# Transformer block: latent and differential attention, gated feed-forward, gated per-layer embedding

A Trainium2 kernel in Tile, and a series of changes to it. Each change is traced through the code, then its result is given.

The kernel projects 512 tokens, in four tiles of 128, to latent and differential queries, keys and values, runs both attentions, adds the output projection to `x_sb`, then adds a gated feed-forward and a gated embedding term. Every projection by a weight matrix is `mm3`: operands are split into `hi` and `lo` parts and three matmuls accumulate in one PSUM bank. The PE instructions keep the printed order through `manual_schedule`, and generators such as `zd_units` and `wo_units` are advanced by `pump` so that their matmuls fall between attention steps. The Scalar engine does copies, activations and the `hi` casts; Vector and GpSimd do subtractions, norms and rotary products. Tiles share slots by tag (three `lg` banks, two `acc` banks, five `hi` and five `lo` weights, two `sq` buffers), and generated semaphores order each reader after its writer and each slot's next writer after its last reader.

## The inputs

The reference program's inputs, by name, type and shape:

~~~text
x: float32 [1, 512, 1024]
p: float32 [1, 1, 512, 256]
attn_norm_g: float32 [1, 1024]
w_in: float32 [1, 1024, 1952]
q_lat_norm_g: float32 [1, 256]
w_uq: float32 [1, 256, 768]
kv_lat_norm_g: float32 [1, 128]
w_ukv: float32 [1, 128, 1024]
mla_q_norm_g: float32 [1, 96]
mla_k_norm_g: float32 [1, 96]
diff_q_norm_g: float32 [1, 64]
diff_k_norm_g: float32 [1, 64]
lambda_q1: float32 [1, 64]
lambda_k1: float32 [1, 64]
lambda_q2: float32 [1, 64]
lambda_k2: float32 [1, 64]
diff_out_norm_g: float32 [1, 128]
rel_bias: float32 [32, 4]
w_out: float32 [1, 1024, 1024]
ffn_norm_g: float32 [1, 1024]
w_gate: float32 [1, 1024, 2816]
w_up: float32 [1, 1024, 2816]
conv_w: float32 [1, 3, 2816]
conv_b: float32 [1, 2816]
w_down: float32 [1, 2816, 1024]
ple_norm_g: float32 [1, 1024]
w_ple_gate: float32 [1, 1024, 1024]
w_ple_proj: float32 [1, 256, 1024]
~~~

## The kernel

This version passes the check below.

~~~python
import math
from contextlib import ExitStack
import numpy as np
import concourse.bass as bass
import concourse.tile as tile
from concourse import mybir
from concourse._compat import with_exitstack
from concourse.masks import make_identity
F32 = mybir.dt.float32
F32R = mybir.dt.float32r
I32 = mybir.dt.int32
AF = mybir.ActivationFunctionType
ALU = mybir.AluOpType
AX = mybir.AxisListType
PS = bass.MemoryType.PSUM
DR = bass.MemoryType.DRAM
P = 128
T = 512
NT = 4
D = 1024
NK = D // P
EPS = 1e-6
MASK = 1e30
H = 8
QK = 96
DH = 4
F = 2816
NF = F // P
LAM0 = 0.8 - 0.6 * math.exp(-0.3 * 0)
NR = 640
C_ATT = 0
C_QL = C_ATT + 8
C_KVL = C_QL + 2
C_GQ = C_KVL + 1
C_GK = C_GQ + 1
C_DGQ = C_GK + 1
C_DGK = C_DGQ + 1
C_OUT = C_DGK + 1
C_CW = C_OUT + 1
C_CB = C_CW + 3 * NF
NCOL = C_CB + NF
DOWN_GROUPS = (6, 6, 6, 4)
FILL_LAT = 5
FILL_LAT2 = 3
FILL_UP = 0
FILL_QK = 4
FILL_MLA7 = (0, 0, 0, 0)
FILL_MLA = (1, 1, 1, 2)
FILL_DIFF = ((1, 1, 1, 2),) * 2 + ((1, 1, 2, 2),) * 2
PM = 5
NW = 5
def _f32(ap):
    return ap.bitcast(F32)
@with_exitstack
def hybrid_block(ctx: ExitStack, tc: tile.TileContext, a: dict, out: bass.AP):
    nc = tc.nc
    V, S, G, TE = nc.vector, nc.scalar, nc.gpsimd, nc.tensor
    ctx.enter_context(tc.manual_schedule(engines={mybir.EngineType.PE}))
    sb = ctx.enter_context(tc.tile_pool(name="sb", bufs=1))
    sm = ctx.enter_context(tc.tile_pool(name="sm", bufs=2))
    pp_ = ctx.enter_context(tc.tile_pool(name="ps", bufs=1, space=PS))
    dram = ctx.enter_context(tc.tile_pool(name="scr", bufs=1, space=DR))
    def bank(tag, name):
        return pp_.tile([P, 512], F32, tag=tag, bufs={"acc": 2, "lg": 3, "tp": 2, "ob": 1}[tag], name=name)
    def tt(name, dtype=F32):
        return sb.tile([P, T], dtype, tag="tt", bufs=16, name=name)
    def sq_tile(name):
        return sb.tile([P, D], F32, tag="sq", bufs=2, name=name)
    def pm_tile(name):
        return sb.tile([P, T], F32, tag="pm", bufs=PM, name=name)
    def pt_tile(name):
        return sb.tile([P, T], F32, tag="pt", bufs=2, name=name)
    def xn_tile(name):
        return sb.tile([P, D], F32, tag="xn", bufs=4, name=name)
    def kv_tile(name, dtype=F32):
        return sb.tile([P, NT, H, 160], dtype, tag="kv", name=name)
    def th_tile(name):
        return sb.tile([P, T], F32R, tag="th", bufs=8, name=name), sb.tile([P, T], F32R, tag="tl", bufs=8, name=name + "l")
    def small(name, shape):
        return sb.tile(shape, F32, name=name)
    def load_raw(src, n, name):
        raw = sb.tile([P, 1024], F32, tag="raw", bufs=3, name=f"raw_{name}")
        nc.sync.dma_start(raw[:, :n], src)
        return raw
    def load_w(src, n, name, eng=None):
        raw = load_raw(src, n, name)
        hi = sb.tile([P, 1024], F32R, tag="hi", bufs=NW, name=f"hi_{name}")
        lo = sb.tile([P, 1024], F32R, tag="lo", bufs=NW, name=f"lo_{name}")
        S.copy(hi[:, :n], raw[:, :n])
        (eng or V).tensor_tensor(lo[:, :n], raw[:, :n], _f32(hi[:, :n]), op=ALU.subtract)
        return hi, lo
    def mm3(ps, blocks, first=True, last=True):
        n = len(blocks)
        for i, (xh, xl, wh, wl) in enumerate(blocks):
            TE.matmul(ps, xh, wh, start=first and i == 0, stop=False)
            TE.matmul(ps, xh, wl, start=False, stop=False)
            TE.matmul(ps, xl, wh, start=False, stop=last and i == n - 1)
    def rsqrt(y, m, n):
        V.tensor_scalar(y.bitcast(I32), m.bitcast(I32), -0.5, 0x5F3759DF, op0=ALU.mult, op1=ALU.add)
        if n == 1:
            t = sm.tile([P, 1], F32, tag="rs_1", name="rs_1")
            for c in (3.0, 12.0, 768.0):
                V.tensor_scalar(t, y, y, m, op0=ALU.mult, op1=ALU.mult)
                V.scalar_tensor_tensor(y, t, -c, y, op0=ALU.add, op1=ALU.mult)
            V.tensor_scalar(y, y, -1.0 / 8192, None, op0=ALU.mult)
            return
        g, t = (sm.tile([P, 64], F32, tag=f"rs_{i}", name=f"rs_{i}")[:, :n] for i in "gt")
        V.tensor_tensor(g, y, m, op=ALU.mult)
        for i in range(3):
            V.scalar_tensor_tensor(t, g, -0.5, y, op0=ALU.mult, op1=ALU.mult)
            V.scalar_tensor_tensor(y, t, 1.5, y, op0=ALU.add, op1=ALU.mult)
            if i < 2:
                V.scalar_tensor_tensor(g, t, 1.5, g, op0=ALU.add, op1=ALU.mult)
    def rms(y, ss, n, width):
        m = sm.tile([P, 64], F32, tag="rs_m", name="rs_m")[:, :n]
        V.tensor_scalar(m, ss, 1.0 / width, EPS, op0=ALU.mult, op1=ALU.add)
        rsqrt(y, m, n)
    def sumsq(x, out_, ss):
        V.tensor_tensor_reduce(out=out_, in0=x, in1=x, scale=1.0, scalar=0.0, op0=ALU.mult, op1=ALU.add, accum_out=ss)
    def split(h_, l_, src, col=None):
        if col is None:
            S.copy(h_, src)
            V.tensor_tensor(l_, src, _f32(h_), op=ALU.subtract)
        else:
            S.activation(h_, src, AF.Identity, scale=col)
            V.scalar_tensor_tensor(l_, src, col, _f32(h_), op0=ALU.mult, op1=ALU.subtract)
    tsl = [slice(t * P, (t + 1) * P) for t in range(NT)]
    cols = small("cols", [P, NCOL])
    nc.sync.dma_start(cols, a["cols"])
    xh, xl, wa = [], [], []
    for kq in range(4):
        raw = xn_tile(f"xT{kq}")
        nc.sync.dma_start(raw.rearrange("p (k t) -> p k t", t=T), a["xT"][2 * kq * P:(2 * kq + 2) * P, :].rearrange("(k p) t -> p k t", p=P))
        wa.append(load_w(a["w_a"][kq], 832, f"a{kq}"))
        for k in (2 * kq, 2 * kq + 1):
            h_, l_ = th_tile(f"xh{k}")
            split(h_, l_, raw[:, (k % 2) * T:(k % 2) * T + T], cols[:, C_ATT + k:C_ATT + k + 1])
            xh.append(h_)
            xl.append(l_)
    ident = small("ident", [P, P])
    make_identity(nc, ident)
    def xblocks(k0, k1, t, wh, wl, n):
        return [
            (xh[k][:, tsl[t]], xl[k][:, tsl[t]], wh[:, (k - k0) * n:(k - k0 + 1) * n], wl[:, (k - k0) * n:(k - k0 + 1) * n])
            for k in range(k0, k1)
        ]
    zps = [bank("acc" if t < 2 else "lg", f"zA{t}") for t in range(NT)]
    for kq in range(4):
        for t in range(NT):
            mm3(zps[t][:, :416], xblocks(2 * kq, 2 * kq + 2, t, *wa[kq], 416), kq == 0, kq == 3)
    ssx, rx = small("ssx", [P, NT]), small("rx", [P, NT])
    xq = kv_tile("xq").rearrange("p t h d -> p t (h d)")
    for t in range(NT):
        nc.sync.dma_start(xq[:, t, :D], a["x"][tsl[t], :])
        if t % 2:
            sumsq(xq[:, t, :D], xq[:, t, :D], ssx[:, t:t + 1])
        else:
            S.activation(xq[:, t, :D], xq[:, t, :D], AF.Square, accum_out=ssx[:, t:t + 1])
    rms(rx, ssx, NT, D)
    ssl, sskr, rl = small("ssl", [P, NT, 2]), small("sskr", [P, NT]), small("rl", [P, NT, 2])
    za = []
    for t in range(NT):
        z_ = tt(f"za{t}")[:, :416]
        S.activation(z_, zps[t][:, :416], AF.Identity, scale=rx[:, t:t + 1])
        za.append(z_)
        for c0, c1, ss in ((0, 256, ssl[:, t, 0:1]), (256, 384, ssl[:, t, 1:2]), (384, 416, sskr[:, t:t + 1])):
            sumsq(z_[:, c0:c1], pt_tile("jk")[:, :c1 - c0], ss)
    V.tensor_scalar(ssl[:, :, 0], ssl[:, :, 0], 0.5, None, op0=ALU.mult)
    rms(rl.rearrange("p t c -> p (t c)"), ssl.rearrange("p t c -> p (t c)"), 2 * NT, 128)
    for t in range(NT):
        V.tensor_scalar(za[t][:, :256], za[t][:, :256], rl[:, t, 0:1], None, op0=ALU.mult)
        V.tensor_scalar(za[t][:, 256:384], za[t][:, 256:384], rl[:, t, 1:2], None, op0=ALU.mult)
    zd = [[], [], []]
    ssd, rd = small("ssd", [P, 2, NT, 8]), small("rd", [P, 2, NT, 8])
    zw = [load_w(a["w_d"][0, kq], 1024, f"d0{kq}") for kq in range(2)]
    wuq, wukv = [[], []], []
    for k in range(2):
        raw = load_raw(a["w_uq"][k], 768, f"uq{k}")
        for c in range(2):
            h_, l_ = tt(f"uqh{k}{c}", F32R)[:, :384], tt(f"uql{k}{c}", F32R)[:, :384]
            split(h_, l_, raw[:, 384 * c:384 * c + 384])
            wuq[c].append((h_, l_))
    raw = load_raw(a["w_ukv"], 1024, "ukv")
    for c in range(2):
        h_, l_ = tt(f"ukvh{c}", F32R), tt(f"ukvl{c}", F32R)
        split(h_, l_, raw[:, 512 * c:512 * c + 512])
        wukv.append((h_, l_))
    def zd_out(c, t, ps):
        z_ = tt(f"zd{c}{t}")
        S.activation(z_, ps, AF.Identity, scale=rx[:, t:t + 1])
        zd[c].append(z_)
        if c < 2:
            sq = sq_tile("sq")[:, :T]
            G.tensor_tensor(sq, z_, z_, op=ALU.mult)
            V.reduce_sum(ssd[:, c, t, :], sq.rearrange("p (m d) -> p m d", d=64), axis=AX.X)
    def zd_norm(c):
        rms(rd[:, c].rearrange("p t m -> p (t m)"), ssd[:, c].rearrange("p t m -> p (t m)"), 8 * NT, 64)
        for t in range(NT):
            zv = zd[c][t].rearrange("p (m d) -> p m d", d=64)
            V.tensor_tensor(zv, zv, rd[:, c, t, :].unsqueeze(2).broadcast_to([P, 8, 64]), op=ALU.mult)
    def zd_units():
        for c in range(3):
            if c == 0:
                ps = [bank("acc" if t < 2 else "lg", f"zd{c}{t}") for t in range(NT)]
                for kq in range(4):
                    w = zw[kq] if kq < 2 else load_w(a["w_d"][c, kq], 1024, f"d{c}{kq}")
                    for t in range(NT):
                        mm3(ps[t], xblocks(2 * kq, 2 * kq + 2, t, *w, 512), kq == 0, kq == 3)
                        if kq == 3:
                            zd_out(c, t, ps[t])
                        yield
            else:
                ws = [load_w(a["w_d"][c, kq], 1024, f"d{c}{kq}", G) for kq in range(4)]
                for t in range(NT):
                    ps = bank("acc", f"zd{c}{t}")
                    for kq in range(4):
                        mm3(ps, xblocks(2 * kq, 2 * kq + 2, t, *ws[kq], 512), kq == 0, kq == 3)
                        if kq == 3:
                            zd_out(c, t, ps)
                        yield
            if c < 2:
                zd_norm(c)
    fill = [zd_units()]
    def pump(n=1):
        for _ in range(n):
            while fill:
                try:
                    next(fill[0])
                    break
                except StopIteration:
                    fill.pop(0)
    pump(FILL_LAT)
    st_ = sb.tile([P, NK, T], F32R, tag="st", name="st")
    st = [st_[:, i] for i in range(NK)]
    lat = []
    for b in range(3):
        ps = bank(("tp", "ob", "tp")[b], f"latT{b}")
        for t in range(NT):
            TE.transpose(ps[:, tsl[t]], za[t][:, b * P:(b + 1) * P], ident)
        split(st[2 * b], st[2 * b + 1], ps, cols[:, C_QL + b:C_QL + b + 1])
        lat.append((st[2 * b], st[2 * b + 1]))
    pump(FILL_LAT2)
    rows = small("rows", [P, 320])
    nc.scalar.dma_start(rows, a["rows"].partition_broadcast(P))
    rtab = small("rtab", [P, NT, 2, 16])
    nc.scalar.dma_start(rtab, a["rope"])
    rc, rs = {}, {}
    for i, w in enumerate(("k", "q")):
        g1 = rows[:, 32 - 32 * i:48 - 32 * i].unsqueeze(1).broadcast_to([P, NT, 16])
        g2 = rows[:, 48 - 32 * i:64 - 32 * i].unsqueeze(1).broadcast_to([P, NT, 16])
        c_, s_ = small(f"rc_{w}", [P, NT, 32]), small(f"rs_{w}", [P, NT, 32])
        G.tensor_tensor(c_[:, :, :16], rtab[:, :, 0, :], g1, op=ALU.mult)
        G.tensor_tensor(c_[:, :, 16:], rtab[:, :, 0, :], g2, op=ALU.mult)
        G.tensor_tensor(s_[:, :, :16], rtab[:, :, 1, :], g2, op=ALU.mult)
        G.tensor_scalar(s_[:, :, :16], s_[:, :, :16], -1.0, None, op0=ALU.mult)
        G.tensor_tensor(s_[:, :, 16:], rtab[:, :, 1, :], g1, op=ALU.mult)
        rc[w], rs[w] = c_, s_
    kr = []
    for t in range(NT):
        kr_ = small(f"kr{t}", [P, 32])
        tmp = sm.tile([P, 32], F32, tag="krt", name="krt")
        zr = za[t][:, 384:416]
        G.tensor_tensor(kr_, zr, rc["k"][:, t, :], op=ALU.mult)
        G.tensor_tensor(tmp[:, :16], zr[:, 16:], rs["k"][:, t, :16], op=ALU.mult)
        G.tensor_tensor(tmp[:, 16:], zr[:, :16], rs["k"][:, t, 16:], op=ALU.mult)
        G.tensor_tensor(kr_, kr_, tmp, op=ALU.add)
        kr.append(kr_)
    qcol = small("qcol", [P, 1])
    V.memset(qcol, QK ** -0.5)
    V.scalar_tensor_tensor(qcol[:64], cols[:64, C_GQ:C_GQ + 1], QK ** -0.5, cols[:64, C_GK:C_GK + 1], op0=ALU.mult, op1=ALU.mult)
    dcol = small("dcol", [P, 1])
    V.scalar_tensor_tensor(dcol, cols[:, C_DGQ:C_DGQ + 1], -(64 ** -0.5), cols[:, C_DGK:C_DGK + 1], op0=ALU.mult, op1=ALU.mult)
    ocol = small("ocol", [P, 1])
    V.tensor_scalar(ocol, cols[:, C_OUT:C_OUT + 1], 1.0 - LAM0, None, op0=ALU.mult)
    qn, kv = [], []
    kvb = kv_tile("kvb")
    ssq, rq = small("ssq", [P, 2, NT, H]), small("rq", [P, 2, NT, H])
    bc = lambda x, n: x.unsqueeze(1).broadcast_to([P, H, n])
    bl = lambda x, n: x.unsqueeze(2).broadcast_to([P, H, n])
    for t in range(NT):
        q_ = xn_tile(f"qn{t}")[:, :H * QK].rearrange("p (h d) -> p h d", d=QK)
        sq = sq_tile("sqq")[:, :H * QK].rearrange("p (h d) -> p h d", d=QK)
        for c in range(2):
            hs = slice(4 * c, 4 * c + 4)
            ps = bank("tp", f"uq{t}{c}")
            mm3(ps[:, :384], [(lat[k][0][:, tsl[t]], lat[k][1][:, tsl[t]], *wuq[c][k]) for k in range(2)])
            pv = ps[:, :384].rearrange("p (h d) -> p h d", d=QK)
            S.copy(q_[:, hs, :], pv)
            S.activation(sq[:, hs, :], pv, AF.Square)
        V.reduce_sum(ssq[:, 0, t], sq, axis=AX.X)
        rt = pm_tile("rt").rearrange("p (i h d) -> p i h d", i=2, d=32)
        tc_, ts_ = rt[:, 0], rt[:, 1]
        G.tensor_tensor(tc_, q_[:, :, 64:], bc(rc["q"][:, t, :], 32), op=ALU.mult)
        V.tensor_tensor(ts_[:, :, :16], q_[:, :, 80:], bc(rs["q"][:, t, :16], 16), op=ALU.mult)
        V.tensor_tensor(ts_[:, :, 16:], q_[:, :, 64:80], bc(rs["q"][:, t, 16:], 16), op=ALU.mult)
        G.tensor_tensor(q_[:, :, 64:], tc_, ts_, op=ALU.add)
        rms(rq[:, 0, t], ssq[:, 0, t], H, QK)
        V.tensor_tensor(q_, q_, bl(rq[:, 0, t], QK), op=ALU.mult)
        qn.append(q_)
        pump(FILL_UP)
    for t in range(NT):
        kv_ = kvb[:, t]
        sqk = sq_tile("sqk")[:, :H * 64].rearrange("p (h d) -> p h d", d=64)
        for c in range(2):
            hs = slice(4 * c, 4 * c + 4)
            ps = bank(("lg", "ob")[c], f"ukv{t}{c}")
            mm3(ps, [(lat[2][0][:, tsl[t]], lat[2][1][:, tsl[t]], *wukv[c])])
            pv = ps.rearrange("p (h d) -> p h d", d=P)
            S.activation(sqk[:, hs, :], pv[:, :, :64], AF.Square)
            S.copy(kv_[:, hs, :64], pv[:, :, :64])
            V.tensor_copy(kv_[:, hs, 96:], pv[:, :, 64:])
        V.reduce_sum(ssq[:, 1, t], sqk, axis=AX.X)
        V.tensor_scalar(ssq[:, 1, t], ssq[:, 1, t], sskr[:, t:t + 1], None, op0=ALU.add)
        rms(rq[:, 1, t], ssq[:, 1, t], H, QK)
        G.tensor_tensor(kv_[:, :, 64:96], bc(kr[t], 32), bl(rq[:, 1, t], 32), op=ALU.mult)
        (V if t == NT - 1 else G).tensor_tensor(kv_[:, :, :64], kv_[:, :, :64], bl(rq[:, 1, t], 64), op=ALU.mult)
        kv.append(kv_)
        pump(FILL_UP)
    lt, ld, nlam = small("lt", [P, 64]), small("ld", [P, 2]), small("nlam", [P, 1])
    for i in range(2):
        V.tensor_tensor(lt, rows[:, 64 + 128 * i:128 + 128 * i], rows[:, 128 + 128 * i:192 + 128 * i], op=ALU.mult)
        V.reduce_sum(ld[:, i:i + 1], lt, axis=AX.X)
    S.activation(ld, ld, AF.Exp)
    V.tensor_tensor(nlam, ld[:, 1:2], ld[:, 0:1], op=ALU.subtract)
    V.tensor_scalar(nlam, nlam, -LAM0, None, op0=ALU.add)
    pump(FILL_QK)
    QT = []
    mq, mk = pm_tile("mq"), pm_tile("mk")
    nc.sync.dma_start(mq[QK:100, :], a["maskq"])
    nc.sync.dma_start(mk[QK:100, :], a["maskk"])
    for i in range(2):
        qh_, kh_, ql_, kl_ = st[4 * i], st[4 * i + 1], st[4 * i + 2], st[4 * i + 3]
        V.tensor_copy(qh_[QK:100, :], mq[QK:100, :])
        V.tensor_copy(kh_[QK:100, :], mk[QK:100, :])
        QT.append((qh_, ql_, kh_, kl_))
    def probs_T(pm, t, name, on_act):
        ps = bank("tp", f"pT{name}")
        n = (t + 1) * P
        for j in range(t + 1):
            TE.transpose(ps[:, tsl[j]], pm[:, tsl[j]], ident)
        pt = pt_tile("pt")
        if on_act:
            S.copy(pt[:, :n], ps[:, :n])
        else:
            V.tensor_copy(pt[:, :n], ps[:, :n])
        return pt
    def mla_q(h):
        qh_, ql_, kh_, kl_ = QT[h % 2]
        ps = bank("tp", f"qT{h}")
        for t in range(NT):
            TE.transpose(ps[:QK, tsl[t]], qn[t][:, h, :], ident)
        split(qh_[:QK], ql_[:QK], ps[:QK], qcol[:QK])
    def mla_k(h):
        qh_, ql_, kh_, kl_ = QT[h % 2]
        ps = bank("tp", f"kT{h}")
        for t in range(NT):
            TE.transpose(ps[:QK, tsl[t]], kv[t][:, h, :QK], ident)
        split(kh_[:QK], kl_[:QK], ps[:QK])
    mla, ymn = {}, []
    def mla_logits(h, t):
        qh_, ql_, kh_, kl_ = QT[h % 2]
        n = (t + 1) * P
        if h % 2 == 0 and t == 0:
            mla["ssum", h // 2] = sm.tile([P, NT, 2], F32, tag="ssum", name="ssum")
        ps = bank("lg", f"ml{h}{t}")
        TE.matmul(ps[:, :n], qh_[:100, tsl[t]], kh_[:100, :n], start=True, stop=False)
        TE.matmul(ps[:, :n], qh_[:QK, tsl[t]], kl_[:QK, :n], start=False, stop=False)
        TE.matmul(ps[:, :n], ql_[:QK, tsl[t]], kh_[:QK, :n], start=False, stop=True)
        nm = sm.tile([P, 1], F32, tag="nm", bufs=4, name="nm")
        V.reduce_max(nm, ps[:, :n], axis=AX.X, negate=True)
        pm = pm_tile("pm")
        S.activation(pm[:, :n], ps[:, :n], AF.Exp, bias=nm, accum_out=mla["ssum", h // 2][:, t, h % 2:h % 2 + 1])
        mla["pm", h, t] = pm
    def mla_pv(h, t):
        hp, c = divmod(h, 2)
        if c == 0 and t == 0:
            mla["po"] = bank("ob", f"mo{hp}")
        po, pt = mla["po"], mla.pop(("pt", h, t))
        w = slice(t * P + 64 * c, t * P + 64 * c + 64)
        for j in range(t + 1):
            TE.matmul(po[:, w], pt[:, tsl[j]], kv[j][:, h, 96:], start=j == 0, stop=j == t)
        if c == 1 and t == NT - 1:
            rcp = sm.tile([P, NT, 2], F32, tag="rcp", name="rcp")
            V.reciprocal(rcp, mla["ssum", hp])
            yn = tt(f"ym{hp}")
            V.tensor_tensor(yn.rearrange("p (t d) -> p t d", d=64), po.rearrange("p (t d) -> p t d", d=64), rcp.rearrange("p t c -> p (t c)").unsqueeze(2).broadcast_to([P, 8, 64]), op=ALU.mult)
            ymn.append(yn)
    strips = []
    def bias_strip():
        oh = sq_tile("oh")[:32, :NR]
        nc.sync.dma_start(oh, a["onehot"])
        tab = small("tab", [32, DH])
        nc.sync.dma_start(tab, a["rel_bias"])
        vec1 = dram.tile([DH, NR], F32, name="vec1")
        vec2 = dram.tile([P, DH, NR], F32, name="vec2")
        vb = sq_tile("vb")[:DH, :NR]
        for c0, c1 in ((0, 512), (512, NR)):
            ps = bank("tp", "vec")
            TE.matmul(ps[:DH, :c1 - c0], tab, oh[:, c0:c1], start=True, stop=True)
            V.tensor_scalar(vb[:, c0:c1], ps[:DH, :c1 - c0], -1.0, None, op0=ALU.mult)
        nc.gpsimd.dma_start(vec1, vb)
        nc.gpsimd.dma_start(vec2, vec1.partition_broadcast(P))
        strip = sb.tile([P, DH, T], F32, tag="strip", name="strip")
        skew = bass.AP(vec2.tensor, vec2.offset + 127, [[DH * NR - 1, P], [NR, DH], [1, T]])
        nc.gpsimd.dma_start(strip, skew)
        V.memset(strip[:64, :, 448:], MASK)
        strips.append(strip)
    yh, yl = [None] * 8, [None] * 8
    def y_split(i, src, col, tag):
        ps = bank(tag, f"yT{i}")
        for t in range(NT):
            TE.transpose(ps[:, tsl[t]], src[:, tsl[t]], ident)
        yh[i], yl[i] = th_tile(f"yh{i}")
        split(yh[i], yl[i], ps, col)
    def yblocks(k0, k1, t, wh, wl):
        return [
            (yh[k][:, tsl[t]], yl[k][:, tsl[t]], wh[:, (k % 2) * 512:(k % 2) * 512 + 512], wl[:, (k % 2) * 512:(k % 2) * 512 + 512])
            for k in range(k0, k1)
        ]
    def add_x(t, dh, ps):
        xs = x_sb[t][:, dh * 512:dh * 512 + 512]
        V.tensor_tensor(xs, xs, ps, op=ALU.add)
    def wo_w(q, dh, eng=None):
        return load_w(a["w_out"][q // 2, q % 2, dh], 1024, f"o{q}{dh}", eng)
    wo2 = []
    def wo_units(qs, nt=NT):
        for dh in range(2):
            ws = [wo_w(q, dh, G) for q in qs]
            if nt < NT:
                wo2.append(ws[0])
            for t in range(nt):
                ps = bank("acc", f"o{qs[0]}{t}{dh}")
                for i, q in enumerate(qs):
                    mm3(ps, yblocks(2 * q, 2 * q + 2, t, *ws[i]), i == 0, i == len(qs) - 1)
                    if i == len(qs) - 1:
                        add_x(t, dh, ps)
                    yield
    df = {}
    def diff_T(h, c):
        ps = bank("tp", f"d{c}T{h}")
        for t in range(NT):
            TE.transpose(ps[:, tsl[t]], zd[c][t][:, h * P:(h + 1) * P], ident)
        h_, l_ = st[4 * (h % 2) + 2 * c], st[4 * (h % 2) + 2 * c + 1]
        split(h_, l_, ps, dcol if c == 0 else None)
        df["qk", h, c] = (h_, l_)
    def diff_logits(h, t):
        n = (t + 1) * P
        if t == 0:
            df["s0", h] = sm.tile([P, NT], F32, tag="s0", name="s0")
        s0 = df["s0", h][:, t:t + 1]
        (qh_, ql_), (kh_, kl_) = df["qk", h, 0], df["qk", h, 1]
        pms, s1 = [], sm.tile([P, 1], F32, tag="s1", bufs=4, name="s1")
        for m in range(2):
            r = slice(64 * m, 64 * m + 64)
            ps = bank("lg", f"dl{h}{t}{m}")
            mm3(ps[:, :n], [(qh_[r, tsl[t]], ql_[r, tsl[t]], kh_[r, :n], kl_[r, :n])])
            pm = pm_tile("pmd")
            nm = sm.tile([P, 1], F32, tag="nm", bufs=4, name="nmd")
            V.tensor_tensor_reduce(out=pm[:, :n], in0=ps[:, :n], in1=strips[0][:, h, T - n:], scale=1.0, scalar=3e38, op0=ALU.add, op1=ALU.min, accum_out=nm)
            S.activation(pm[:, :n], pm[:, :n], AF.Exp, bias=nm, scale=-1.0, accum_out=s0 if m == 0 else s1)
            pms.append(pm)
        cf = sm.tile([P, 1], F32, tag="cf", bufs=4, name="cf")
        V.reciprocal(cf, s1)
        V.scalar_tensor_tensor(cf, cf, nlam, s0, op0=ALU.mult, op1=ALU.mult)
        V.scalar_tensor_tensor(pms[0][:, :n], pms[1][:, :n], cf, pms[0][:, :n], op0=ALU.mult, op1=ALU.add)
        df["pm", h, t] = pms[0]
    def diff_pv(h, t):
        if t == 0:
            df["po"] = bank("ob", f"do{h}")
        po, pt = df["po"], df.pop(("pt", h, t))
        for j in range(t + 1):
            TE.matmul(po[:, tsl[t]], pt[:, tsl[j]], zd[2][j][:, h * P:(h + 1) * P], start=j == 0, stop=j == t)
        if t < NT - 1:
            return
        s0 = df["s0", h]
        yn = tt(f"yd{h}")
        sq = sq_tile("sqo")[:, :T]
        S.activation(sq, po, AF.Square)
        S.copy(yn, po)
        sso = sm.tile([P, NT], F32, tag="sso", name="sso")
        V.reduce_sum(sso, sq.rearrange("p (t d) -> p t d", d=P), axis=AX.X)
        mo, ro = sm.tile([P, NT], F32, tag="mo", name="mo"), sm.tile([P, NT], F32, tag="ro", name="ro")
        V.scalar_tensor_tensor(mo, s0, EPS, s0, op0=ALU.mult, op1=ALU.mult)
        V.scalar_tensor_tensor(mo, sso, 1.0 / P, mo, op0=ALU.mult, op1=ALU.add)
        rsqrt(ro, mo, NT)
        yv = yn.rearrange("p (t d) -> p t d", d=P)
        V.tensor_tensor(yv, yv, ro.unsqueeze(2).broadcast_to([P, NT, P]), op=ALU.mult)
        df["y", h] = yn
    dslots = [(h, t) for h in range(DH) for t in range(NT)]
    x_sb = []
    def load_x():
        for t in range(NT):
            x_sb.append(xn_tile(f"x{t}"))
            nc.sync.dma_start(x_sb[t], a["x"][tsl[t], :])
    last_mla = [
        lambda: diff_T(0, 0),
        lambda: diff_T(0, 1),
        lambda: (y_split(0, ymn[0], None, "acc"), y_split(1, ymn[1], None, "acc"), load_x()),
        lambda: y_split(2, ymn[2], None, "acc"),
    ]
    slots = [(h, t) for h in range(H) for t in range(NT)]
    mla_q(0)
    pump()
    mla_k(0)
    pump()
    mla_logits(0, 0)
    for i, (h, t) in enumerate(slots):
        if i + 1 < len(slots):
            mla_logits(*slots[i + 1])
        if h + 1 < H and t < 2:
            (mla_q, mla_k)[t](h + 1)
        pump(FILL_MLA[t] if h < H - 1 else FILL_MLA7[t])
        if i == 6:
            bias_strip()
        if h == H - 1:
            if t == 0:
                pump(100)
                fill.append(wo_units((0, 1)))
            last_mla[t]()
        mla["pt", h, t] = probs_T(mla.pop(("pm", h, t)), t, f"m{h}{t}", t % 2)
        if i:
            mla_pv(*slots[i - 1])
    diff_logits(0, 0)
    mla_pv(*slots[-1])
    y_split(3, ymn[3], None, "acc")
    diff_logits(0, 1)
    for i, (h, t) in enumerate(dslots):
        if i + 2 < len(dslots):
            diff_logits(*dslots[i + 2])
        if h + 1 < DH and t < 2:
            diff_T(h + 1, t)
        pump(FILL_DIFF[h][t])
        df["pt", h, t] = probs_T(df.pop(("pm", h, t)), t, f"d{h}{t}", True)
        if i:
            diff_pv(*dslots[i - 1])
        if h and t == 3:
            y_split(4 + h - 1, df["y", h - 1], ocol, "tp")
            if h == 2:
                fill.append(wo_units((2,), 2))
    pump()
    diff_pv(*dslots[-1])
    pump(100)
    gb = sb.tile([P, 2, D], F32, tag="strip", name="gb")
    nc.scalar.dma_start(gb, a["rows2"].partition_broadcast(P))
    wo3 = [wo_w(3, dh) for dh in range(2)]
    early = {}
    for t, dh in ((0, 0), (0, 1), (1, 0), (1, 1), (2, 0)):
        early[t, dh] = bank("acc" if t == 0 else "lg", f"o3{t}{dh}")
        if t < 2:
            mm3(early[t, dh], yblocks(6, 7, t, *wo3[dh]), True, False)
        else:
            mm3(early[t, dh], yblocks(4, 6, t, *wo2[dh]), True, False)
            mm3(early[t, dh], yblocks(6, 7, t, *wo3[dh]), False, False)
    y_split(7, df["y", 3], ocol, "tp")
    nss = {}
    def nsq(t, dh):
        if dh == 0:
            nss[t] = sm.tile([P, 2], F32, tag="nss", bufs=4, name="nss")
        S.activation(pt_tile("nsq"), x_sb[t][:, dh * 512:dh * 512 + 512], AF.Square, accum_out=nss[t][:, dh:dh + 1])
    def wo_last(t):
        for dh in range(2):
            if (t, dh) in early:
                ps = early[t, dh]
                mm3(ps, yblocks(7, 8, t, *wo3[dh]), False, True)
            else:
                ps = bank("acc", f"o3{t}{dh}")
                mm3(ps, yblocks(4, 6, t, *wo2[dh]), True, False)
                mm3(ps, yblocks(6, 8, t, *wo3[dh]), False, True)
            add_x(t, dh, ps)
            nsq(t, dh)
    def norm(t, g_):
        ss, r = sm.tile([P, 1], F32, tag="ss1", name="ss1"), sm.tile([P, 1], F32, tag="r1", name="r1")
        V.tensor_tensor(ss, nss[t][:, 0:1], nss[t][:, 1:2], op=ALU.add)
        rms(r, ss, 1, D)
        xn = sq_tile("xn_")
        for b in range(2):
            c = slice(512 * b, 512 * b + 512)
            V.scalar_tensor_tensor(xn[:, c], x_sb[t][:, c], r, g_[:, c], op0=ALU.mult, op1=ALU.mult)
        return xn
    def norm_T(t, xn, hh, hl):
        for b in range(2):
            ps = bank("tp" if b else "ob", f"hT{t}{b}")
            for k in range(4):
                kk = 4 * b + k
                TE.transpose(ps[:, tsl[k]], xn[:, kk * P:(kk + 1) * P], ident)
            split(hh[:, 4 * b:4 * b + 4, tsl[t]], hl[:, 4 * b:4 * b + 4, tsl[t]], ps.rearrange("p (k t) -> p k t", t=P))
    h2h = sb.tile([P, NK, T], F32R, tag="st", name="h2h")
    h2l = kv_tile("h2l", F32R).rearrange("p t h d -> p (t h d)")[:, :NK * T].rearrange("p (k t) -> p k t", t=T)
    ah, al = {}, {}
    def gu_w(f):
        return [load_w(a[w][f], 1024, f"{w[2]}{f}", G if f < 2 else V) for w in ("w_gate", "w_up")]
    def gu_mm(w, ps, c0, c1):
        mm3(ps[:, c0:c1], [(w[0][:, tsl_k[k]], w[1][:, tsl_k[k]], h2h[:, k, c0:c1], h2l[:, k, c0:c1]) for k in range(NK)])
    tsl_k = [slice(k * P, (k + 1) * P) for k in range(NK)]
    def gu_post(f, pg_, pu):
        cv, av = pm_tile("cv"), pm_tile("av")
        cw = [cols[:, C_CW + j * NF + f:C_CW + j * NF + f + 1] for j in range(3)]
        S.activation(cv, pg_, AF.Identity, bias=cols[:, C_CB + f:C_CB + f + 1], scale=cw[2])
        V.scalar_tensor_tensor(cv[:, 1:], pg_[:, :T - 1], cw[1], cv[:, 1:], op0=ALU.mult, op1=ALU.add)
        V.scalar_tensor_tensor(cv[:, 2:], pg_[:, :T - 2], cw[0], cv[:, 2:], op0=ALU.mult, op1=ALU.add)
        S.activation(cv, cv, AF.Silu)
        V.tensor_tensor(av, cv, pu, op=ALU.mult)
        ah[f], al[f] = th_tile(f"ah{f}") if f % 2 else (tt(f"ah{f}", F32R), tt(f"al{f}", F32R))
        split(ah[f], al[f], av)
    def gu_full(f):
        wg, wu = gu_w(f)
        pg_, pu = bank("acc", f"g{f}"), bank("lg", f"u{f}")
        gu_mm(wg, pg_, 0, T)
        gu_mm(wu, pu, 0, T)
        gu_post(f, pg_, pu)
    def down_w(f0, nf, dh):
        return [load_w(a["w_down"][f0 // 2 + i, dh], 1024, f"dn{f0}{dh}{i}") for i in range(nf // 2)]
    def down(f0, nf, dh, t, ws):
        ps = bank("tp", f"dn{f0}{dh}{t}")
        b_ = []
        for i in range(nf):
            wh, wl = ws[i // 2]
            w = slice((i % 2) * 512, (i % 2) * 512 + 512)
            b_.append((ah[f0 + i][:, tsl[t]], al[f0 + i][:, tsl[t]], wh[:, w], wl[:, w]))
        mm3(ps, b_)
        add_x(t, dh, ps)
    def down_all(f0, nf, dh):
        ws = down_w(f0, nf, dh)
        for t in range(NT):
            down(f0, nf, dh, t, ws)
    xn = {}
    wo_last(0)
    wo_last(1)
    xn[0] = norm(0, gb[:, 0])
    wo_last(2)
    xn[1] = norm(1, gb[:, 0])
    norm_T(0, xn[0], h2h, h2l)
    wo_last(3)
    norm_T(1, xn[1], h2h, h2l)
    xn[2] = norm(2, gb[:, 0])
    xn[3] = norm(3, gb[:, 0])
    fw, fb = {}, {}
    for f in range(2):
        fw[f], fb[f] = gu_w(f), (bank("acc", f"g{f}"), bank("lg", f"u{f}"))
        for i in range(2):
            gu_mm(fw[f][i], fb[f][i], 0, 256)
        norm_T(2 + f, xn[2 + f], h2h, h2l)
    for f in range(2):
        for i in range(2):
            gu_mm(fw[f][i], fb[f][i], 256, 512)
        gu_post(f, *fb[f])
    groups, f0 = [], 0
    for nf in DOWN_GROUPS:
        groups.append((f0, nf))
        f0 += nf
    done = 2
    for gi, (f0, nf) in enumerate(groups[:-1]):
        while done <= f0 + nf:
            gu_full(done)
            done += 1
        down_all(f0, nf, 0)
        if gi + 2 < len(groups):
            down_all(f0, nf, 1)
    while done < NF:
        gu_full(done)
        done += 1
    down_all(*groups[-2], 1)
    dw = [down_w(*groups[-1], dh) for dh in range(2)]
    praw = load_raw(a["pT"], 1024, "p")
    ptw = [th_tile(f"pt{k}") for k in range(2)]
    for k in range(2):
        split(*ptw[k], praw[:, k * T:k * T + T])
    h3h = sb.tile([P, NK, T], F32R, tag="st", name="h3h")
    h3l = kv_tile("h3l", F32R).rearrange("p t h d -> p (t h d)")[:, :NK * T].rearrange("p (k t) -> p k t", t=T)
    for t in range(NT):
        for dh in range(2):
            down(*groups[-1], dh, t, dw[dh])
            nsq(t, dh)
        if t > 1:
            norm_T(t - 2, xn[t - 2], h3h, h3l)
        xn[t] = norm(t, gb[:, 1])
    def ple_w(dh):
        wpp = load_w(a["w_pp"][dh], 1024, f"pp{dh}", G)
        return wpp, [load_w(a["w_pg"][kq, dh], 1024, f"pg{kq}{dh}") for kq in range(4)]
    def ple(t, dh, w, c0=0, c1=512):
        wpp, ws = w
        n = c1 - c0
        pp = bank("lg", f"pp{t}{dh}")
        mm3(pp[:, :n], [(ptw[k][0][:, tsl[t]], ptw[k][1][:, tsl[t]], wpp[0][:, k * 512 + c0:k * 512 + c1], wpp[1][:, k * 512 + c0:k * 512 + c1]) for k in range(2)])
        ps = bank("acc", f"pg{t}{dh}")
        b_ = []
        for k in range(NK):
            wh, wl = ws[k // 2]
            w_ = slice((k % 2) * 512 + c0, (k % 2) * 512 + c1)
            b_.append((h3h[:, k, tsl[t]], h3l[:, k, tsl[t]], wh[:, w_], wl[:, w_]))
        mm3(ps[:, :n], b_)
        sg, ot = pm_tile("sg")[:, :n], pm_tile("ot")[:, :n]
        S.activation(sg, ps[:, :n], AF.Sigmoid)
        V.tensor_tensor(sg, sg, pp[:, :n], op=ALU.mult)
        cs = slice(dh * 512 + c0, dh * 512 + c1)
        V.tensor_tensor(ot, x_sb[t][:, cs], sg, op=ALU.add)
        nc.sync.dma_start(out[0, tsl[t], cs], ot)
    w0 = ple_w(0)
    ple(0, 0, w0)
    norm_T(2, xn[2], h3h, h3l)
    ple(1, 0, w0)
    norm_T(3, xn[3], h3h, h3l)
    ple(2, 0, w0)
    ple(3, 0, w0)
    w1 = ple_w(1)
    for t in range(NT - 1):
        ple(t, 1, w1)
    ple(NT - 1, 1, w1, 0, 256)
    ple(NT - 1, 1, w1, 256, 512)
def _bucket(rel):
    import jax.numpy as jnp
    nb = 16
    n = np.abs(rel)
    nf = jnp.maximum(jnp.asarray(n, jnp.int32), 1).astype(jnp.float32)
    large = 8 + (jnp.log(nf / 8) / math.log(1024 / 8) * 8).astype(jnp.int32)
    large = np.minimum(np.asarray(large), nb - 1)
    return (rel > 0) * nb + np.where(n < 8, n, large)
def _constants():
    half = 16
    inv = (np.float32(10000.0) ** (-np.arange(half, dtype=np.float32) / np.float32(half))).astype(np.float32)
    ang = np.arange(T, dtype=np.float32)[:, None] * inv[None, :]
    tab = np.stack([np.cos(ang), np.sin(ang)], 1).astype(np.float32)
    rope = np.ascontiguousarray(tab.reshape(NT, P, 2, half).transpose(1, 0, 2, 3))
    rel = np.arange(NR) - 511
    onehot = np.zeros((32, NR), np.float32)
    onehot[_bucket(rel), np.arange(NR)] = 1.0
    maskq = np.zeros((NT, T), np.float32)
    maskk = np.zeros((NT, T), np.float32)
    for t in range(NT):
        maskq[t, t * P:t * P + 64] = 1.0
        maskk[t, t * P + 64:(t + 1) * P] = -MASK
    return {"rope": rope, "onehot": onehot, "maskq": maskq, "maskk": maskk}
def _tiles(w, kb, n):
    K, N = w.shape
    v = w.reshape(K // P // kb, kb, P, N // n, n).transpose(0, 3, 2, 1, 4)
    return np.ascontiguousarray(v.reshape(K // P // kb, N // n, P, kb * n))
def arrays(i):
    g = lambda n: np.asarray(i[n])[0]
    r = {}
    x = np.asarray(i["x"])[0]
    r["x"] = np.ascontiguousarray(x)
    r["xT"] = np.ascontiguousarray(x.T)
    r["pT"] = np.ascontiguousarray(np.asarray(i["p"])[0, 0].T.reshape(2, P, T).transpose(1, 0, 2).reshape(P, 2 * T))
    w = g("w_in")
    r["w_a"] = _tiles(w[:, :416], 2, 416)[:, 0]
    r["w_d"] = np.ascontiguousarray(_tiles(w[:, 416:], 2, 512).transpose(1, 0, 2, 3))
    r["w_uq"] = np.ascontiguousarray(g("w_uq").reshape(2, P, 768))
    r["w_ukv"] = np.ascontiguousarray(g("w_ukv"))
    r["w_out"] = _tiles(g("w_out"), 2, 512).reshape(2, 2, 2, P, 1024)
    r["w_gate"] = _tiles(g("w_gate"), 8, P)[0]
    r["w_up"] = _tiles(g("w_up"), 8, P)[0]
    r["w_down"] = _tiles(g("w_down"), 2, 512)
    r["w_pg"] = _tiles(g("w_ple_gate"), 2, 512)
    r["w_pp"] = _tiles(g("w_ple_proj"), 2, 512)[0]
    cols = np.zeros((P, NCOL), np.float32)
    cols[:, C_ATT:C_ATT + 8] = g("attn_norm_g").reshape(8, P).T
    cols[:, C_QL:C_QL + 2] = g("q_lat_norm_g").reshape(2, P).T
    cols[:, C_KVL] = g("kv_lat_norm_g")
    cols[:64, C_GQ] = g("mla_q_norm_g")[:64]
    cols[:64, C_GK] = g("mla_k_norm_g")[:64]
    for m in range(2):
        cols[64 * m:64 * m + 64, C_DGQ] = g("diff_q_norm_g")
        cols[64 * m:64 * m + 64, C_DGK] = g("diff_k_norm_g")
    cols[:, C_OUT] = g("diff_out_norm_g")
    for j in range(3):
        cols[:, C_CW + j * NF:C_CW + (j + 1) * NF] = g("conv_w")[j].reshape(NF, P).T
    cols[:, C_CB:C_CB + NF] = g("conv_b").reshape(NF, P).T
    r["cols"] = cols
    r["rows"] = np.concatenate([g("mla_q_norm_g")[64:], g("mla_k_norm_g")[64:], g("lambda_q1"), g("lambda_k1"), g("lambda_q2"), g("lambda_k2")])
    r["rows2"] = np.stack([g("ffn_norm_g"), g("ple_norm_g")])
    r["rel_bias"] = np.ascontiguousarray(np.asarray(i["rel_bias"]))
    r.update(_constants())
    return r
def kernel(**inputs):
    import concourse.bacc as _bacc
    from concourse.bass_utils import run_bass_kernel_spmd as _run
    nc = _bacc.Bacc("TRN2", target_bir_lowering=False, num_devices=1)
    arrs = arrays(inputs)
    aps = {k: nc.dram_tensor(f"in_{k}", v.shape, mybir.dt.from_np(v.dtype), kind="ExternalInput").ap() for k, v in arrs.items()}
    out = nc.dram_tensor("out_0", (1, T, D), F32, kind="ExternalOutput").ap()
    with tile.TileContext(nc) as tc:
        hybrid_block(tc, aps, out)
    r = _run(nc, [{f"in_{k}": v for k, v in arrs.items()}], core_ids=[0])
    return r.results[0]["out_0"]
~~~

## The check

Each version is built for the chip and then run in the instruction-level simulator with its race detector on. The run must end, and the outputs must be finite and agree with the reference within bounds. A version can fail by a data race (a PSUM bank conflict among them), a semaphore race, a deadlock, NaN or inf, wrong values, a read of memory that it has not written, or a refusal by the build. The simulator fills memory that was never written with NaN and refuses most reads of bytes that still belong to an earlier tile. Tile gives a tile its slot at its first write; tiles of one tag take their slots in the order in which the code first writes them, while other ready work may be reordered; a deadlock over slots is found when the kernel is built.

## Change 1, to the kernel above

~~~diff
--- before.py
+++ after.py
@@ -41,7 +41,6 @@
 NCOL = C_CB + NF
 DOWN_GROUPS = (6, 6, 6, 4)
 FILL_LAT = 5
-FILL_LAT2 = 3
 FILL_UP = 0
 FILL_QK = 4
 FILL_MLA7 = (0, 0, 0, 0)
@@ -239,7 +238,6 @@
             TE.transpose(ps[:, tsl[t]], za[t][:, b * P:(b + 1) * P], ident)
         split(st[2 * b], st[2 * b + 1], ps, cols[:, C_QL + b:C_QL + b + 1])
         lat.append((st[2 * b], st[2 * b + 1]))
-    pump(FILL_LAT2)
     rows = small("rows", [P, 320])
     nc.scalar.dma_start(rows, a["rows"].partition_broadcast(P))
     rtab = small("rtab", [P, NT, 2, 16])
@@ -274,11 +272,12 @@
     V.tensor_scalar(ocol, cols[:, C_OUT:C_OUT + 1], 1.0 - LAM0, None, op0=ALU.mult)
     qn, kv = [], []
     kvb = kv_tile("kvb")
-    ssq, rq = small("ssq", [P, 2, NT, H]), small("rq", [P, 2, NT, H])
+    ssq, rq = small("ssq", [P, NT, 16]), small("rq", [P, NT, 16])
     bc = lambda x, n: x.unsqueeze(1).broadcast_to([P, H, n])
     bl = lambda x, n: x.unsqueeze(2).broadcast_to([P, H, n])
     for t in range(NT):
         q_ = xn_tile(f"qn{t}")[:, :H * QK].rearrange("p (h d) -> p h d", d=QK)
+        kv_ = kvb[:, t]
         sq = sq_tile("sqq")[:, :H * QK].rearrange("p (h d) -> p h d", d=QK)
         for c in range(2):
             hs = slice(4 * c, 4 * c + 4)
@@ -287,19 +286,7 @@
             pv = ps[:, :384].rearrange("p (h d) -> p h d", d=QK)
             S.copy(q_[:, hs, :], pv)
             S.activation(sq[:, hs, :], pv, AF.Square)
-        V.reduce_sum(ssq[:, 0, t], sq, axis=AX.X)
-        rt = pm_tile("rt").rearrange("p (i h d) -> p i h d", i=2, d=32)
-        tc_, ts_ = rt[:, 0], rt[:, 1]
-        G.tensor_tensor(tc_, q_[:, :, 64:], bc(rc["q"][:, t, :], 32), op=ALU.mult)
-        V.tensor_tensor(ts_[:, :, :16], q_[:, :, 80:], bc(rs["q"][:, t, :16], 16), op=ALU.mult)
-        V.tensor_tensor(ts_[:, :, 16:], q_[:, :, 64:80], bc(rs["q"][:, t, 16:], 16), op=ALU.mult)
-        G.tensor_tensor(q_[:, :, 64:], tc_, ts_, op=ALU.add)
-        rms(rq[:, 0, t], ssq[:, 0, t], H, QK)
-        V.tensor_tensor(q_, q_, bl(rq[:, 0, t], QK), op=ALU.mult)
-        qn.append(q_)
-        pump(FILL_UP)
-    for t in range(NT):
-        kv_ = kvb[:, t]
+        V.reduce_sum(ssq[:, t, :8], sq, axis=AX.X)
         sqk = sq_tile("sqk")[:, :H * 64].rearrange("p (h d) -> p h d", d=64)
         for c in range(2):
             hs = slice(4 * c, 4 * c + 4)
@@ -307,15 +294,24 @@
             mm3(ps, [(lat[2][0][:, tsl[t]], lat[2][1][:, tsl[t]], *wukv[c])])
             pv = ps.rearrange("p (h d) -> p h d", d=P)
             S.activation(sqk[:, hs, :], pv[:, :, :64], AF.Square)
-            S.copy(kv_[:, hs, :64], pv[:, :, :64])
+            V.tensor_copy(kv_[:, hs, :64], pv[:, :, :64])
             V.tensor_copy(kv_[:, hs, 96:], pv[:, :, 64:])
-        V.reduce_sum(ssq[:, 1, t], sqk, axis=AX.X)
-        V.tensor_scalar(ssq[:, 1, t], ssq[:, 1, t], sskr[:, t:t + 1], None, op0=ALU.add)
-        rms(rq[:, 1, t], ssq[:, 1, t], H, QK)
-        G.tensor_tensor(kv_[:, :, 64:96], bc(kr[t], 32), bl(rq[:, 1, t], 32), op=ALU.mult)
-        (V if t == NT - 1 else G).tensor_tensor(kv_[:, :, :64], kv_[:, :, :64], bl(rq[:, 1, t], 64), op=ALU.mult)
+        V.reduce_sum(ssq[:, t, 8:], sqk, axis=AX.X)
+        V.tensor_scalar(ssq[:, t, 8:], ssq[:, t, 8:], sskr[:, t:t + 1], None, op0=ALU.add)
+        rt = pm_tile("rt").rearrange("p (i h d) -> p i h d", i=2, d=32)
+        tc_, ts_ = rt[:, 0], rt[:, 1]
+        G.tensor_tensor(tc_, q_[:, :, 64:], bc(rc["q"][:, t, :], 32), op=ALU.mult)
+        V.tensor_tensor(ts_[:, :, :16], q_[:, :, 80:], bc(rs["q"][:, t, :16], 16), op=ALU.mult)
+        V.tensor_tensor(ts_[:, :, 16:], q_[:, :, 64:80], bc(rs["q"][:, t, 16:], 16), op=ALU.mult)
+        G.tensor_tensor(q_[:, :, 64:], tc_, ts_, op=ALU.add)
+        rms(rq[:, t], ssq[:, t], 16, QK)
+        G.tensor_tensor(kv_[:, :, 64:96], bc(kr[t], 32), bl(rq[:, t, 8:], 32), op=ALU.mult)
+        V.tensor_tensor(q_, q_, bl(rq[:, t, :8], QK), op=ALU.mult)
+        V.tensor_tensor(kv_[:, :, :64], kv_[:, :, :64], bl(rq[:, t, 8:], 64), op=ALU.mult)
+        qn.append(q_)
         kv.append(kv_)
-        pump(FILL_UP)
+        if t < NT - 1:
+            pump(FILL_UP)
     lt, ld, nlam = small("lt", [P, 64]), small("ld", [P, 2]), small("nlam", [P, 1])
     for i in range(2):
         V.tensor_tensor(lt, rows[:, 64 + 128 * i:128 + 128 * i], rows[:, 128 + 128 * i:192 + 128 * i], op=ALU.mult)
@@ -588,7 +584,7 @@
     h2l = kv_tile("h2l", F32R).rearrange("p t h d -> p (t h d)")[:, :NK * T].rearrange("p (k t) -> p k t", t=T)
     ah, al = {}, {}
     def gu_w(f):
-        return [load_w(a[w][f], 1024, f"{w[2]}{f}", G if f < 2 else V) for w in ("w_gate", "w_up")]
+        return load_w(a["w_gate"][f], 1024, f"g{f}"), load_w(a["w_up"][f], 1024, f"u{f}")
     def gu_mm(w, ps, c0, c1):
         mm3(ps[:, c0:c1], [(w[0][:, tsl_k[k]], w[1][:, tsl_k[k]], h2h[:, k, c0:c1], h2l[:, k, c0:c1]) for k in range(NK)])
     tsl_k = [slice(k * P, (k + 1) * P) for k in range(NK)]
~~~

The change merges the `q_` and `kv_` loops into one with a single `rms` per token tile, drops `pump(FILL_LAT2)`, and moves several operations to the Vector engine. Two things are to be checked: whether every `lg` bank the loop and `mla_logits` request can be freed while `zd_units` holds its open ones, and whether each half of `ssq[:, t]` is complete, `sskr` included, before `rms` reads it.

`zd_units` opens four banks in its first four units: `zd00` and `zd01` in `acc`, `zd02` and `zd03` in two of the three `lg` slots. `pump(FILL_LAT)` runs 5 units, `pump(FILL_QK)` 4 and two `pump()` calls 2, so 11 of the 16 units with c = 0 precede `mla_logits(0, 0)`. Head 0 pumps 5 more, and units 15 and 16 close both banks just after `mla_logits(1, 0)`. Until then the third slot serves four `ukv` banks and five logits banks in turn. Their readers are `S.activation` and two `V.tensor_copy`, or `V.reduce_max` and the `AF.Exp`. These readers take no `zd` product as input, so each use frees the slot for the next.

`V.reduce_sum(ssq[:, t, :8], sq, axis=AX.X)` writes the query half. The key half is a `reduce_sum` into `ssq[:, t, 8:]` and then the in-place add of `sskr[:, t:t + 1]`, which `sumsq` filled in the `za` loop. `rms(rq[:, t], ssq[:, t], 16, QK)` is printed after these and depends on both halves, so it reads 16 final sums.

The subtractions for `g0`, `u0`, `g1` and `u1`, now on the Vector engine, wait for `lo` slots whose last matmuls, in `wo_units` and `wo_last`, are printed earlier.

Verdict: it passes the check.

Result: the version passed the check.

## Change 2, on top of change 1

~~~diff
--- before.py
+++ after.py
@@ -101,7 +101,7 @@
             for c in (3.0, 12.0, 768.0):
                 V.tensor_scalar(t, y, y, m, op0=ALU.mult, op1=ALU.mult)
                 V.scalar_tensor_tensor(y, t, -c, y, op0=ALU.add, op1=ALU.mult)
-            V.tensor_scalar(y, y, -1.0 / 8192, None, op0=ALU.mult)
+            V.tensor_scalar(y, y, -1.0 / 512, None, op0=ALU.mult)
             return
         g, t = (sm.tile([P, 64], F32, tag=f"rs_{i}", name=f"rs_{i}")[:, :n] for i in "gt")
         V.tensor_tensor(g, y, m, op=ALU.mult)
@@ -209,7 +209,7 @@
                             zd_out(c, t, ps[t])
                         yield
             else:
-                ws = [load_w(a["w_d"][c, kq], 1024, f"d{c}{kq}", G) for kq in range(4)]
+                ws = [load_w(a["w_d"][c, kq], 1024, f"d{c}{kq}") for kq in range(4)]
                 for t in range(NT):
                     ps = bank("acc", f"zd{c}{t}")
                     for kq in range(4):
~~~

The change replaces the closing factor of the one-column `rsqrt` with -1/512 and moves the `lo` subtraction of the later `w_d` weights from GpSimd to the Vector engine. Two things are to be checked: whether the Vector engine's wait for a `lo` slot never blocks work that frees that slot, and whether the closing factor cancels the scale that constants 3, 12 and 768 leave in `y`.

The tags `hi` and `lo` have five slots each. The weights with c = 1 load after all 16 units with c = 0: `d10` takes the slot of `a3`, and `d11` to `d13` those of `d00` to `d02`. The weights with c = 2 load after the 16 units with c = 1 and take the slots of `d03` and `d10` to `d12`. Each matmul that frees a slot is printed before the waiting subtraction and needs only work printed before that subtraction, including the `S.activation` calls that free its banks. The wait ends.

With n = 1 each step is y = (m·y² − c)·y. Constant 3 gives −2r, with r a Newton estimate of 1/√m. Constant 12 gives 4(m·r² − 3)·(−2r), which is 16r for the next estimate. Constant 768 gives 256(m·r² − 3)·16r, which is −8192r. Times −1/512 that leaves 16r.

`norm` reaches this branch through `rms(r, ss, 1, D)`, so `h2h` is 16 times too large. Gate and up both grow, `av` grows about 256 times for a large positive gate, and `down` adds it to `x_sb`.

Verdict: it gives wrong values.

Result: the version gave wrong values.

~~~text
output 0 (1, 512, 1024): relative error 5.040e+01 (under 2e-2 is asked for); farthest at (0, 144, 950): -828.1898803710938 for -0.11062866449356079
~~~

## Change 3, to the kernel above

~~~diff
--- before.py
+++ after.py
@@ -588,7 +588,7 @@
     h2l = kv_tile("h2l", F32R).rearrange("p t h d -> p (t h d)")[:, :NK * T].rearrange("p (k t) -> p k t", t=T)
     ah, al = {}, {}
     def gu_w(f):
-        return [load_w(a[w][f], 1024, f"{w[2]}{f}", G if f < 2 else V) for w in ("w_gate", "w_up")]
+        return load_w(a["w_gate"][f], 1024, f"g{f}"), load_w(a["w_up"][f], 1024, f"u{f}")
     def gu_mm(w, ps, c0, c1):
         mm3(ps[:, c0:c1], [(w[0][:, tsl_k[k]], w[1][:, tsl_k[k]], h2h[:, k, c0:c1], h2l[:, k, c0:c1]) for k in range(NK)])
     tsl_k = [slice(k * P, (k + 1) * P) for k in range(NK)]
@@ -671,8 +671,8 @@
         for dh in range(2):
             down(*groups[-1], dh, t, dw[dh])
             nsq(t, dh)
-        if t > 1:
-            norm_T(t - 2, xn[t - 2], h3h, h3l)
+        if t:
+            norm_T(t - 1, xn[t - 1], h3h, h3l)
         xn[t] = norm(t, gb[:, 1])
     def ple_w(dh):
         wpp = load_w(a["w_pp"][dh], 1024, f"pp{dh}", G)
@@ -697,11 +697,9 @@
         nc.sync.dma_start(out[0, tsl[t], cs], ot)
     w0 = ple_w(0)
     ple(0, 0, w0)
-    norm_T(2, xn[2], h3h, h3l)
-    ple(1, 0, w0)
     norm_T(3, xn[3], h3h, h3l)
-    ple(2, 0, w0)
-    ple(3, 0, w0)
+    for t in range(1, NT):
+        ple(t, 0, w0)
     w1 = ple_w(1)
     for t in range(NT - 1):
         ple(t, 1, w1)
~~~

The change runs `norm_T` one tile behind `norm` in the last down-projection loop, leaves only `norm_T(3)` after the first `ple`, and does the `lo` subtraction of all gate and up weights on the Vector engine. Two things are to be checked: whether each `xn[t]` gets one of the two `sq` slots without a circular wait, and whether every slice of `h3h` and `h3l` is written before the `ple` that reads it.

Each `norm` writes one `sq_tile("xn_")`, and the tag `sq` has two slots. In iteration t of the last loop `norm_T(t - 1, xn[t - 1], h3h, h3l)` is printed before `norm(t, gb[:, 1])`. The slot that `xn[t]` takes was last read by the transposes of `norm_T(t - 2)`, one iteration earlier in PE order. Those transposes wait on `xn[t - 2]`, written earlier still, and on `ob` and `tp` banks freed by earlier splits and `add_x`. Every wait points backwards, so no circle forms.

`norm_T(t)` covers all eight k at `tsl[t]`. Tiles 0, 1 and 2 are written inside the loop, before `ple(0, 0, w0)`; tile 3 follows it and precedes `ple(t, 0, w0)` for t = 1 to 3. Each `ple` reads only `tsl[t]`, so its slices are written.

For the gate and up weights, `wo2` and `wo3` hold four of the five `lo` slots. `g0` takes the fifth; `u0`, `g1` and `u1` take slots that `wo_last(3)`, printed earlier, frees. The subtraction itself is unchanged.

Verdict: it passes the check.

Result: the version passed the check.

## Change 4, to the kernel above

~~~diff
--- before.py
+++ after.py
@@ -210,7 +210,7 @@
                             zd_out(c, t, ps[t])
                         yield
             else:
-                ws = [load_w(a["w_d"][c, kq], 1024, f"d{c}{kq}", G) for kq in range(4)]
+                ws = [load_w(a["w_d"][c, kq], 1024, f"d{c}{kq}") for kq in range(4)]
                 for t in range(NT):
                     ps = bank("acc", f"zd{c}{t}")
                     for kq in range(4):
~~~

The change moves the `lo` subtraction for the second and third `w_d` column groups in `zd_units` from GpSimd to the Vector engine. Two things are to be checked: whether the five `hi` and `lo` slots are released by matmuls that wait on no Vector work queued behind the subtraction, and whether each `lo` tile still holds `raw` minus `hi` when `mm3` reads it.

The tags `hi` and `lo` have five slots, filled in the order `a0` to `a3`, `d00` to `d03`, `d10` to `d13`, `d20` to `d23`, so each load takes over the slot of the load five places before it. `d13` follows `d02`, whose last matmul is in unit 12, and the c = 1 loads come in unit 17. `d23` follows `d12`, last read in unit 31, and the c = 2 loads come in unit 33. PE keeps the printed order. Those matmuls need `xh`, `xl`, weights loaded earlier and banks that the `S.activation` of the `za` loop or of `zd_out` frees. The Vector work they need is printed ahead of the subtraction, so the subtraction never waits on itself.

`(eng or V).tensor_tensor(lo[:, :n]` reads `raw` after its DMA and `hi` after `S.copy`. A `raw` slot is reused only after both of its readers. `mm3` reads `wl` in its second matmul, which depends on the subtraction, and the next writer of that `lo` slot waits for that matmul. The Trainium skill's page "VectorE: DVE Perf Modes" gives fp32 compute, so `lo` holds `raw` minus `hi`.

Verdict: it passes the check.

Result: the version passed the check.

## Change 5, on top of change 3

~~~diff
--- before.py
+++ after.py
@@ -546,11 +546,7 @@
     early = {}
     for t, dh in ((0, 0), (0, 1), (1, 0), (1, 1), (2, 0)):
         early[t, dh] = bank("acc" if t == 0 else "lg", f"o3{t}{dh}")
-        if t < 2:
-            mm3(early[t, dh], yblocks(6, 7, t, *wo3[dh]), True, False)
-        else:
-            mm3(early[t, dh], yblocks(4, 6, t, *wo2[dh]), True, False)
-            mm3(early[t, dh], yblocks(6, 7, t, *wo3[dh]), False, False)
+        mm3(early[t, dh], yblocks(6, 7, t, *wo3[dh]), True, False)
     y_split(7, df["y", 3], ocol, "tp")
     nss = {}
     def nsq(t, dh):
@@ -564,8 +560,7 @@
                 mm3(ps, yblocks(7, 8, t, *wo3[dh]), False, True)
             else:
                 ps = bank("acc", f"o3{t}{dh}")
-                mm3(ps, yblocks(4, 6, t, *wo2[dh]), True, False)
-                mm3(ps, yblocks(6, 8, t, *wo3[dh]), False, True)
+                mm3(ps, yblocks(6, 8, t, *wo3[dh]))
             add_x(t, dh, ps)
             nsq(t, dh)
     def norm(t, g_):
~~~

The change removes the `yblocks(4, 6)` matmuls with `wo2` from the `early` banks and from `wo_last`, leaving only the `wo3` products there. Two things are to be checked: whether the `wo2` product reaches `x_sb[t]` exactly once for all four `t`, and whether each `early` bank's accumulation starts with a `start=True` matmul and stays open until `wo_last` closes it.

`add_x` accumulates the output projection into `x_sb[t]` in two places. `wo_units((0, 1))` runs with `nt=NT` and adds `yblocks` 0 to 3 for all four t. `wo_units((2,), 2)` multiplies `yblocks` 4 and 5 by the `wo2` weights, but its loop `for t in range(nt)` has nt = 2, so it adds them for t = 0 and 1. In `wo_last` the banks now hold `yblocks` 6 and 7 only. Tiles 0 and 1 get the `wo2` product once; tiles 2 and 3, tokens 256 to 511, get it zero times. Blocks 4 and 5 are differential heads 0 and 1, so half the tokens lose two of the eight blocks of their attention output.

Each of the five `early` banks opens with `yblocks(6, 7)` and first = True, which sets `start=True` on its first matmul, and stays open until `mm3(ps, yblocks(7, 8, t, *wo3[dh]), False, True)`. The other three banks run `yblocks(6, 8)` as one complete group. The accumulation itself holds.

`norm` and the feed-forward then read incomplete `x_sb[2]` and `x_sb[3]`, so those output rows are wrong.

Verdict: it gives wrong values.

Result: the version gave wrong values.

~~~text
output 0 (1, 512, 1024): relative error 2.485e-01 (under 2e-2 is asked for); farthest at (0, 461, 261): -3.326698064804077 for 2.733524799346924
~~~
